# Two-layer trunk: mixers, cross-attention and sixteen-expert feed-forward

A Trainium2 kernel in raw Bass, and a series of changes to it. Each change is traced through the code, then its result is given.

The kernel runs a trunk of `L` = 2 layers over 256 tokens, each layer made of several sequence mixers, a merge, cross-attention and a loop over 16 experts. TensorE fills the eight PSUM banks, ScalarE and VectorE evacuate and transform them, and GpSimd loads the layer's parameters, computes parts of the scan and adds the merged branches. Every engine runs its own loop over layers, and semaphores order them: `done` increments a name, and `need` waits for `l * per + k`, so counts run on from layer to layer. GpSimd starts a layer's parameter loads behind `layer_done`. In the expert loop `gu_ev`, `he_ready`, `dn_mm` and `dn_ev` pass banks and `heT` between TensorE and VectorE, with `gu_ev` and `dn_ev` given a head start of 4.

## The inputs

The reference program's inputs, by name, type and shape:

~~~text
x: float32 [1, 256, 1024]
mem: float32 [1, 256, 1024]
positions: int32 [1, 256]
norm_mix: float32 [2, 1024]
w_in: float32 [2, 1024, 6840]
conv_w: float32 [2, 3, 256]
conv_b: float32 [2, 256]
gla_a_up: float32 [2, 16, 256]
gla_a_b: float32 [2, 256]
gla_norm: float32 [2, 256]
s5_lambda_re: float32 [2, 16, 64]
s5_lambda_im: float32 [2, 16, 64]
s5_log_dt: float32 [2, 16]
s5_b_re: float32 [2, 16, 64, 16]
s5_b_im: float32 [2, 16, 64, 16]
s5_c_re: float32 [2, 16, 16, 64]
s5_c_im: float32 [2, 16, 16, 64]
s5_d: float32 [2, 256]
s5_w_glu: float32 [2, 256, 256]
s5_b_glu: float32 [2, 256]
w_branch: float32 [2, 4, 256, 1024]
w_out: float32 [2, 1024, 1024]
norm_cross: float32 [2, 1024]
w_cq: float32 [2, 1024, 512]
w_ckv: float32 [2, 1024, 1024]
w_co: float32 [2, 512, 1024]
norm_ffn: float32 [2, 1024]
w_route_group: float32 [2, 1024, 4]
b_route_group: float32 [2, 4]
w_route_expert: float32 [2, 1024, 16]
b_route_expert: float32 [2, 16]
w_e_gate: float32 [2, 16, 1024, 512]
w_e_up: float32 [2, 16, 1024, 512]
w_e_down: float32 [2, 16, 512, 1024]
norm_mem: float32 [1024]
norm_final: float32 [1024]
~~~

## The kernel

This version passes the check below. Parts that the changes do not touch are left out, as marked.

~~~python
from contextlib import ExitStack
import numpy as np
import concourse.bass as bass
from concourse import mybir
ALU = mybir.AluOpType
ACT = mybir.ActivationFunctionType
F32 = mybir.dt.float32
I32 = mybir.dt.int32
AX = mybir.AxisListType.X
P = 128
D = 1024
S = 256
TB = S // P
KD = D // P
L = 2
EPS = 1e-6
W = 256
PI = float(np.pi)
C_H, C_B, C_C = 0, 256, 512
G_Q, G_K, G_V, G_R, G_A = 768, 1024, 1280, 1536, 1792
S_U, D_Q, D_K, D_V, I_Q, I_K, I_W, GATES = 1808, 2064, 2320, 2384, 2448, 2704, 2736, 2744
NS = 3
SLOT = KD * 512
N_EXP = 16
TOPK = 64
NEG = -1.0e30
TAKEN = -3.0e38
DENSE = ["m5", "m3", "m1", "m2", "m4", "m0", "g0", "g1", "g2", "g3", "ckv0", "ckv1", "br01",
         "g4", "g5", "g6", "g7", "br23", "wo0", "wo1", "cq", "co"]
MIX_COLS = {"m5": (D_K, GATES), "m3": (S_U, D_K), "m1": (C_C, G_K), "m2": (G_K, G_R),
            "m4": (G_R, S_U), "m0": (C_H, C_C)}
ND = len(DENSE)
NCH = ND + 3 * N_EXP
PER = dict(
# ... lines 35 to 47 left out
def bc(ap, shape):
    return ap.broadcast_to(shape)
def trunk(nc, T, out):
    with ExitStack() as ctx:
        def sb(name, shape, dt=F32):
            return ctx.enter_context(nc.sbuf_tensor(name, shape, dt))
        sems = {}
        def sem(name):
            if name not in sems:
                sems[name] = ctx.enter_context(nc.semaphore(name))
            return sems[name]
        bank = [ctx.enter_context(nc.psum_tensor(f"bank{i}", [P, 512], F32)) for i in range(8)]
# ... lines 60 to 136 left out
        E = sb("E", [P, 2, 8, S])
# ... lines 138 to 164 left out
            def __init__(self, eng, name):
                self.e, self.name, self.n, self.l, self.base = eng, name, 0, None, 0
                self.own = sem(name + "_steps")
            def link(self, ins):
                ins.then_inc(self.own, 1)
                self.n += 1
                self.e.wait_ge(self.own, self.base + self.n)
                if self.name in ("pool", "pe"):
                    self.settle()
            def enter(self, l, stride):
                self.l, self.before, self.stride = l, self.n, stride
                self.base, self.n = l * stride + self.n, 0
            def leave(self):
                assert self.n < self.stride, (self.name, self.n)
                self.e.sem_inc(self.own, self.stride - self.n)
                self.base, self.n, self.l = L * self.stride + self.before, 0, None
            def done(self, ins, name, times=1):
                ins.then_inc(sem(name), 1)
                produced[name] = produced.get(name, 0) + times
            def need(self, name, k):
                per = PER[name]
                l = self.l if self.l is not None else L
                self.e.wait_ge(sem(name), l * per + k)
                if self.name == "pool" or self.name == "sp":
                    self.settle()
            def settle(self):
                self.e.sem_inc(sem("settled"), 1)
# ... lines 192 to 205 left out
            def k_tiles(ap):
                return ap.rearrange("o (p k) n -> p (o k) n", p=P)
# ... lines 208 to 227 left out
        def slot(s, k, n):
            return ring[:, s, 0:k * n].rearrange("p (k n) -> p k n", n=n)
# ... lines 230 to 250 left out
        def _(pe):
# ... lines 252 to 254 left out
            def chunk(i):
                s = slot_of[i]
                pe.wait_ge(ld[s], q.l * (16 * loads[s]) + 16 * nth[i])
                return s
            def tokens_major(dst, src, w, nk):
                for k in range(nk):
                    ins = mm(dst, src(k), w(k), start=(k == 0), stop=(k == nk - 1))
                return ins
            def transposes(need_h):
                for t in range(TB):
                    need_h(t)
                    if t == 0:
                        continue
                    for j in range(4):
                        for k in (2 * j, 2 * j + 1):
                            for tb in range(TB):
                                ins = tr(bank[4 + j][:, (k % 2) * S + tb * P:(k % 2) * S + tb * P + P],
                                         h[:, tb, k::KD], ident[:])
                        q.done(ins, "tp_mm")
# ... lines 274 to 284 left out
            with pe.Fori(0, L) as l:
# ... lines 286 to 289 left out
                def feature_major(dst, s, n, c0, m=P, src=hT):
                    w = slot(s, KD, n)
                    for k in range(KD):
                        ins = mm(dst, w[:, k, c0:c0 + m], src[:, k, :], start=(k == 0), stop=(k == KD - 1))
                    return ins
                def token_major(dst, s, n, c0, c1, tb, src=hT):
                    w = slot(s, KD, n)
                    for k in range(KD):
                        ins = mm(dst, src[:, k, tb * P:tb * P + P], w[:, k, c0:c1], start=(k == 0), stop=(k == KD - 1))
                    return ins
# ... lines 300 to 304 left out
                def used(ins):
                    pass
# ... lines 307 to 448 left out
                for n in (0, 2, 1):
# ... lines 450 to 452 left out
                    for hd in range(4):
                        ins = mm(bank[4][64 * (hd % 2):64 * (hd % 2) + 64, n * P + (hd // 2) * 64:n * P + (hd // 2) * 64 + 64],
                                 ketok[r:r + 64, n // 2, hd * 64:hd * 64 + 64], gv[r:r + 64, n // 2, hd * 64:hd * 64 + 64],
                                 start=True, stop=True)
                q.done(ins, "u_mm")
                gates(3)
                q.need("st_ready", 1)
                q.need("dl_ev", 1)
                for tb in range(TB):
                    for hd in range(4):
                        c = slice(hd * 64, hd * 64 + 64)
                        mm(bank[4 + tb][:, c], attm[:, tb, hd, :], gv[:, tb, c], start=(hd == 0), stop=False,
                           skip_group_check=True)
                    for half in range(2):
                        n = 2 * tb + half
                        if n == 0:
                            continue
                        for hp in range(2):
                            ins = mm(bank[4 + tb][64 * half:64 * half + 64, hp * P:hp * P + P],
                                     gq[:, hp, n * 64:n * 64 + 64], state[:, n - 1, hp, :],
                                     start=False, stop=(half == 1 and hp == 1), skip_group_check=True)
                    q.done(ins, "o_mm")
                q.need("p_ready", 1)
                q.need("dl_ev", 3)
                for u, b in ((0, 6), (1, 7), (2, 4)):
                    if b == 4:
                        q.need("o_done", 1)
                    for hd in range(4):
                        src = dl[:, 0, hd * P:hd * P + P] if u == 0 else \
                            dl[:, 1:3].rearrange("p a (g s) -> p (a g) s", s=S)[:, hd, (u - 1) * P:u * P]
                        ins = tr(bank[b][:, hd * P:hd * P + P], src, ident[:])
                    q.done(ins, "pt_mm")
                q.need("pt_ev", 3)
                for hd in range(4):
                    r = 64 * (hd % 2)
                    c = (hd // 2) * S
                    mm(bank[5][r:r + 64, c:c + P], dt_[:, 0, 64:128], pT[:, 0, hd, :], start=True, stop=True)
                    mm(bank[5][r:r + 64, c + P:c + S], dt_[:, 0, 64:128], pT[:, 1, hd, :], start=True, stop=False)
                    ins = mm(bank[5][r:r + 64, c + P:c + S], dt_[:, 1, 64:128], pT[:, 2, hd, :], start=False, stop=True)
                q.done(ins, "od_mm")
                for j in range(2):
# ... lines 494 to 496 left out
                def cross_keys():
                    s = chunk(DENSE.index("ckv0"))
                    for b in range(2):
                        q.need("gate_ev", 5 + b)
                        for j in range(2):
                            ins = feature_major(bank[b][:, j * S:j * S + S], s, 512, (2 * b + j) * P, src=memT)
                        q.done(ins, "ckv_mm")
                    q.need("ckv_mm", 2)
                    pe.sem_inc(sem("used"), 1)
                def cross_values():
                    s = chunk(DENSE.index("ckv1"))
                    for tb in range(TB):
                        q.need("gate_ev", 7 + tb)
                        q.done(token_major(bank[2 + tb][:], s, 512, 0, 512, tb, src=memT), "ckv_mm")
                    q.need("ckv_mm", 4)
                    pe.sem_inc(sem("used"), 1)
                def drive(t):
                    b = (4, 7)[t % 2]
                    r = 32 * (t % 4)
                    if t >= 2:
                        q.need("bu_ev", t - 1)
                    for ri in range(2):
                        ins = mm(bank[b][:, ri * S:ri * S + S], bT[r:r + 32, ri, t // 4, :], uT[r:r + 32, t // 4, :],
                                 start=True, stop=True)
                    q.done(ins, "bu_mm")
                def read_out(t):
                    r = 32 * (t % 4)
                    q.need("xs", t + 1)
                    if t == 0:
                        q.need("od_ev", 1)
                    for ri in range(2):
                        ins = mm(bank[5][r:r + 32, (t // 4) * S:(t // 4) * S + S], cT[:, ri, t // 4, r:r + 32],
                                 xb[:, t % 2, ri, :], start=(ri == 0), stop=(ri == 1))
                    q.done(ins, "yk")
# ... lines 531 to 546 left out
                def merge(i):
                    src = (yaT, ybT, ycT, ydT)[i]
                    s = slot_of[DENSE.index("br01" if i < 2 else "br23")]
                    w = slot(s, 4, D)
                    for tb in range(TB):
                        for nh in range(2):
# ... lines 553 to 555 left out
                            elif i == 2:
                                q.need("gate_ev", 13 + tb * 2 + nh)
                            else:
                                q.need("mg_ev", n - 3)
                            for j in range(2):
# ... lines 561 to 575 left out
                merge(3)
                q.need("glu_ev", 2) if False else None
                q.need("mg_add", 16)
                transposes(lambda t: None)
                q.need("tp_v", 4)
                q.need("tp_a", 4)
                for nh in range(2):
                    i = DENSE.index(f"wo{nh}")
                    s = chunk(i)
                    for tb in range(TB):
                        if nh == 0:
                            q.need("mg_ev", 13 + tb)
                        else:
                            q.need("mg_ev", 15 + tb)
                        q.done(token_major(bank[2 * nh + tb][:], s, 512, 0, 512, tb), "wo_mm")
# ... lines 591 to 603 left out
                for tb in range(TB):
                    for hd in range(4):
                        ins = mm(bank[4 + 2 * tb + hd // 2][:, (hd % 2) * S:(hd % 2) * S + S],
                                 qTx[:, hd, tb * P:tb * P + P], kTx[:, hd, :], start=True, stop=True)
                        if hd % 2:
                            q.done(ins, "cl_mm")
# ... lines 610 to 645 left out
                with pe.Fori(0, N_EXP) as e:
                    for j in range(2):
                        pe.wait_ge(ld[e_slot[j]], l * (16 * loads[e_slot[j]]) + e * 16 + 16 * nth[ND + j])
                        w = slot(e_slot[j], KD, 512)
                        for ft in range(4):
                            if j == 0:
                                pe.wait_ge(sem("gu_ev"), l * 64 + e * 4 + ft + 1)
                            for k in range(KD):
                                ins = mm(bank[ft][:, j * S:j * S + S], w[:, k, ft::4], hT[:, k, :],
                                         start=(k == 0), stop=(k == KD - 1))
                            if j == 1:
# ... lines 657 to 664 left out
                    for tb in range(TB):
                        for nh in range(2):
                            b = tb * 2 + nh
                            pe.wait_ge(sem("dn_ev"), l * 64 + e * 4 + b + 1)
                            for ft in range(4):
                                ins = mm(bank[4 + b][:], heT[:, ft, tb * P:tb * P + P], w[:, ft, nh * 512:nh * 512 + 512],
                                         start=(ft == 0), stop=(ft == 3))
                            ins.then_inc(sem("dn_mm"), 1)
                    pe.wait_ge(sem("dn_mm"), l * 64 + e * 4 + 4)
                    pe.sem_inc(sem("used"), 1)
                q.leave()
        @block.scalar
        def _(act):
            q = Order(act, "act")
            A = nc.scalar.activation
            def copy(dst, src, **kw):
                return A(dst, src, ACT.Copy, **kw)
# ... lines 682 to 693 left out
            def norm_stats(u):
                for tb in range(TB):
                    q.done(A(kTx_junk(u), x[:, tb, :], ACT.Square, accum_out=st[:, 0, tb:tb + 1]), "sumsq")
                    q.need("sumsq", 2 * u + tb + 1)
                q.need("meansq", u + 1)
                q.done(A(st[:, 2, :], st[:, 1, :], ACT.Sqrt), "root")
            def kTx_junk(u):
                return h[:, 1, :]
            def norm_evacuate(u, g):
                for j in (1, 3):
                    q.need("tp_mm", 4 * u + j + 1)
                    for i in range(2):
                        k = 2 * j + i
                        ins = A(hT[:, k, :], bank[4 + j][:, i * S:i * S + S], ACT.Copy, scale=g_fm[:, g, k:k + 1])
                    q.done(ins, "tp_a")
            with act.Fori(0, L) as l:
# ... lines 710 to 732 left out
                for n, (dst, b) in enumerate(((qTd, 4), (kTd, 5), (qiT, 6))):
                    q.need("sa_mm", n + 1)
                    q.done(copy(flat(dst), bank[b][:]), "sa_ev")
                def gate(g):
                    i = (g // 2) % 2
                    for tb in range(TB):
                        q.need("gate_mm", 2 * g + tb + 1)
                        if g == 4 and tb == 0:
                            q.need("mg_add", 8)
                        q.done(A(gs[:, tb, i, (g % 2) * 512:(g % 2) * 512 + 512], bank[2 * (g % 2) + tb][:], ACT.Sigmoid), "gate_ev")
                q.need("mix_ev", 9)
                q.done(A(flat(gr), flat(gr), ACT.Silu), "sr")
                q.need("ls_in", 1)
                q.link(A(flat(zb), flat(za), ACT.Abs))
                q.link(A(flat(zb), flat(zb), ACT.Exp, scale=-1.0))
                q.done(A(flat(zb), flat(zb), ACT.Ln, bias=1.0), "ls_ex")
                gate(0)
                for n in range(8):
                    q.need("ix_mm", n + 1)
                    if n >= 2:
                        q.need("ix_acc", n - 1)
                    c = slice(0, 2 * S if n < 4 else 2 * P)
                    q.done(A(rl[:, n % 2, c], bank[4 + n % 4][:, c], ACT.Relu), "ix_ev")
                gate(1)
                q.need("gla_cum", 1)
                A(flat(eb), flat(za), ACT.Exp, scale=1.0 / 16)
                A(flat(en), flat(za), ACT.Exp, scale=-1.0 / 16)
                q.done(A(flat(ke), flat(zb), ACT.Exp, scale=1.0 / 16), "gla_exp")
                q.need("bt_mm", 1)
                q.done(copy(bT[:].rearrange("p a b c -> p (a b c)"), bank[7][:]), "bc_ev")
                q.need("ct_mm", 1)
                q.done(copy(cT[:].rearrange("p a b c -> p (a b c)"), bank[6][:]), "bc_ev")
                gate(2)
                q.need("ketok_mm", 1)
                q.done(copy(flat(ketok), bank[6][:]), "ketok_ev")
                gate(3)
                for tb in range(TB):
                    q.need("mx", tb + 1)
                    for hd in range(4):
                        v = dl[:, 0, hd * P:hd * P + P] if tb == 0 else \
                            dl[:, 1:3].rearrange("p a (g s) -> p (a g) s", s=S)[:, hd, :]
                        ins = A(v, v, ACT.Exp, bias=dstat[:, 0, tb, hd:hd + 1], accum_out=dstat[:, 1, tb, hd:hd + 1])
                    q.done(ins, "ex")
                for tb in range(TB):
# ... lines 777 to 828 left out
                with act.Fori(0, N_EXP) as e:
                    for ft in range(4):
                        act.wait_ge(sem("gu_mm"), l * 64 + e * 4 + ft + 1)
                        act.wait_ge(sem("gu_ev"), l * 64 + e * 4 + ft + 1)
                        A(sg[:, ft, :], bank[ft][:, 0:S], ACT.Silu).then_inc(sem("gu_sg"), 1)
                act.wait_ge(sem("dn_ev"), l * 64 + 64 + 4)
                q.leave()
# ... lines 836 to 840 left out
        def _(pool):
            q = Order(pool, "pool")
            g = nc.gpsimd
            def load(dst, src, name):
                pool.dma_start(dst, src, allow_slow_non_contiguous=True).then_inc(sem(name), 16)
            load(h[:], T["mem"].rearrange("o (t p) n -> p (o t) n", p=P), "mem_loaded")
            load(pos_i[:], T["positions"].rearrange("o (t p) -> p (o t)", p=P), "pos_loaded")
            load(g_fm[:, 3, :], T["norm_mem"].rearrange("(p k) -> p k", p=P), "gm_loaded")
            q.link(g.memset(ident[:], 0.0))
            g.affine_select(out=ident[:], in_=ident[:], compare_op=ALU.not_equal, fill=1.0, base=0,
                            pattern=[[-1, P]], channel_multiplier=1).then_inc(sem("ident_ready"), 1)
            q.link(g.memset(gla_mask[:], 1.0))
            q.link(g.affine_select(out=gla_mask[:], in_=gla_mask[:], compare_op=ALU.is_ge, fill=0.0, base=0,
                                   pattern=[[1, P]], channel_multiplier=-1))
            q.link(g.affine_select(out=gla_mask[:, 64:128], in_=gla_mask[:, 64:128], compare_op=ALU.is_ge, fill=0.0,
                                   base=-64, pattern=[[0, 64]], channel_multiplier=1))
            q.link(g.memset(cneg[:], 0.0))
            q.link(g.affine_select(out=cneg[:], in_=cneg[:], compare_op=ALU.is_ge, fill=NEG, base=0,
                                   pattern=[[-1, P]], channel_multiplier=1))
            q.link(g.memset(scan_keep[:], 1.0))
            q.link(g.memset(scan_keep[:].rearrange("p (c j) -> p c j", j=64)[:, :, 0], 0.0))
            q.link(g.memset(mask_b[0:64, 0:1], 1.0))
            q.link(g.memset(mask_b[64:128, 0:1], 0.0))
            q.link(g.memset(mask_b[0:64, 1:2], 0.0))
            q.link(g.memset(mask_b[64:128, 1:2], 1.0))
            g.memset(junk[:], 0.0)
            g.iota(mc_i[:], pattern=[[0, 1]], base=0, channel_multiplier=1).then_inc(sem("masks_ready"), 1)
            with pool.Fori(0, L) as l:
                q.enter(l, 256)
                pool.wait_ge(sem("layer_done"), l + 1)
                one = bass.ds(l, 1)
                fm = lambda t: t[one].rearrange("o (p k) -> p (o k)", p=P)
                jp = lambda t: t[one].rearrange("o (j p) -> p (o j)", p=P)
                def par(dst, src):
                    load(dst, src, "par_loaded")
                par(g_fm[:, 0, :], fm(T["norm_mix"]))
                for i, n in enumerate(("s5_lambda_re", "s5_lambda_im")):
                    par(lam[:, i, :], T[n][one].rearrange("o (t g) s -> (g s) (o t)", g=2))
                for g2 in range(2):
                    par(lam[64 * g2:64 * g2 + 64, 2, :],
                        T["s5_log_dt"][one].rearrange("o (t g) -> g (o t)", g=2)[g2:g2 + 1].broadcast_to([64, 8]))
                for i, n in enumerate(("s5_b_re", "s5_b_im")):
                    par(s5_b[:, i], T[n][one].rearrange("o (t g) s c -> (g s) (o t) c", g=2))
                for i, n in enumerate(("s5_c_re", "s5_c_im")):
                    par(s5_c[:, i], T[n][one].rearrange("o (a g) c s -> (g c) (o a) s", a=2))
                par(g_fm[:, 1, :], fm(T["norm_cross"]))
                par(g_fm[:, 2, :], fm(T["norm_ffn"]))
                par(conv_w[:], T["conv_w"][one].rearrange("o k (j p) -> p (o k) j", p=P))
                par(conv_b[:], jp(T["conv_b"]))
                par(a_up[:], T["gla_a_up"][one].rearrange("o r n -> r (o n)"))
                par(a_b[:], jp(T["gla_a_b"]))
# ... lines 892 to 905 left out
                while m < S:
                    for t0 in range(0, 8, 8):
                        mm_ = m
                        for r in range(2):
# ... lines 910 to 914 left out
                            if r == 0:
                                g.tensor_tensor(ta, E[:, 0, :, 0:mm_], wre, ALU.mult)
                                q.link(g.tensor_tensor(tb_, E[:, 1, :, 0:mm_], wim, ALU.mult))
                                q.link(g.tensor_tensor(E[:, 0, :, m:2 * m], ta, tb_, ALU.subtract))
                            else:
                                g.tensor_tensor(ta, E[:, 0, :, 0:mm_], wim, ALU.mult)
                                q.link(g.tensor_tensor(tb_, E[:, 1, :, 0:mm_], wre, ALU.mult))
# ... lines 922 to 947 left out
                    q.need("xs", t + 1)
                for n in range(16):
                    i, tb, nh = n // 4, (n // 2) % 2, n % 2
                    q.need("mg_ev", n + 1)
                    src = gs[:, tb, i % 2, nh * 512:nh * 512 + 512]
                    dst_ = h[:, tb, nh * 512:nh * 512 + 512]
                    if i == 0:
                        q.done(g.tensor_copy(dst_, src), "mg_add")
                    else:
                        q.need("mg_add", n - 3)
                        q.done(g.tensor_tensor(dst_, dst_, src, ALU.add), "mg_add")
                q.leave()
            pool.wait_ge(sem("dn_ev"), 4 + 64 * L)
            load(g_out, T["norm_final"].rearrange("(o n) -> o n", o=1).broadcast_to([P, D]), "go_loaded")
        @block.vector
        def _(dve):
            q = Order(dve, "dve")
            v = nc.vector
            flat = lambda t: t[:].rearrange("p a b -> p (a b)")
            flat3 = lambda t: t[:].rearrange("p a b c -> p (a b c)")
            link = q.link
            dve.sem_inc(sem("layer_done"), 1)
            dve.sem_inc(sem("gu_ev"), 4)
            dve.sem_inc(sem("dn_ev"), 4)
            dve.wait_ge(sem("m_sumsq"), 2)
            v.tensor_scalar(st[:, 1, :], st[:, 0, :], 1.0 / D, EPS, ALU.mult, ALU.add).then_inc(sem("m_meansq"), 1)
            inv = (500000.0 ** (-np.arange(8) * 0.125)).astype(np.float32)
            for i in range(8):
                v.memset(invf[:, i:i + 1], float(inv[i]))
            dve.wait_ge(sem("pos_loaded"), 16)
            link(v.tensor_copy(pos_f[:], pos_i[:]))
            link(v.tensor_tensor(ang[:], bc(pos_f[:].unsqueeze(2), [P, TB, 8]),
                                 bc(invf[:].unsqueeze(1), [P, TB, 8]), ALU.mult))
            def reduce_angle(a, r_sin, r_cos, t0, t1):
                magic = 1.5 * 2.0 ** 23
                c1 = 6.28125
                c2 = float(np.float32(2 * np.pi - c1)) if False else 0.0019350051879882812
                c3 = float(2 * np.pi - c1 - c2)
                link(v.tensor_scalar(t0, a, 1.0 / (2 * PI), magic, ALU.mult, ALU.add))
                link(v.tensor_scalar(t0, t0, magic, None, ALU.subtract))
                link(v.scalar_tensor_tensor(out=t1, in0=t0, scalar=-c1, in1=a, op0=ALU.mult, op1=ALU.add))
                link(v.scalar_tensor_tensor(out=t1, in0=t0, scalar=-c2, in1=t1, op0=ALU.mult, op1=ALU.add))
                link(v.scalar_tensor_tensor(out=t1, in0=t0, scalar=-c3, in1=t1, op0=ALU.mult, op1=ALU.add))
# ... lines 991 to 993 left out
            reduce_angle(ang[:].rearrange("p t f -> p (t f)"), rr[:, 0, :], rr[:, 1, :], rr[:, 2, :], rr[:, 3, :])
            dve.sem_inc(sem("ang_ready"), 1)
            dve.wait_ge(sem("masks_ready"), 1)
            link(v.tensor_scalar(mc_j[:], mc_i[:], 4, 1, ALU.logical_shift_right, ALU.bitwise_and))
            link(v.tensor_copy(mask_c[:, 1:2], mc_j[:]))
            link(v.tensor_scalar(mask_c[:, 0:1], mask_c[:, 1:2], -1.0, 1.0, ALU.mult, ALU.add))
            dve.wait_ge(sem("m_root"), 1)
            link(v.reciprocal(st[:, 3, :], st[:, 2, :]))
            for tb in range(TB):
                v.tensor_scalar(h[:, tb, :], h[:, tb, :], st[:, 3, tb:tb + 1], None, ALU.mult).then_inc(sem("m_h_ready"), 1)
            dve.wait_ge(sem("gm_loaded"), 16)
            for j in range(4):
                dve.wait_ge(sem("m_tp_mm"), j + 1)
                v.tensor_tensor(memT[:, 2 * j:2 * j + 2, :], bank[4 + j][:].rearrange("p (k s) -> p k s", k=2),
                                bc(g_fm[:, 3, 2 * j:2 * j + 2].unsqueeze(2), [P, 2, S]), ALU.mult).then_inc(sem("m_tp_v"), 1)
            dve.wait_ge(sem("rope_ready"), 2)
            def norm_h(u):
                q.need("sumsq", 2 * u + 2)
                q.done(v.tensor_scalar(st[:, 1, :], st[:, 0, :], 1.0 / D, EPS, ALU.mult, ALU.add), "meansq")
                q.need("root", u + 1)
                link(v.reciprocal(st[:, 3, :], st[:, 2, :]))
                for tb in range(TB):
                    q.done(v.tensor_scalar(h[:, tb, :], x[:, tb, :], st[:, 3, tb:tb + 1], None, ALU.mult), "h_ready")
            def norm_evacuate(u, g):
                for j in (0, 2):
                    q.need("tp_mm", 4 * u + j + 1)
                    q.done(v.tensor_tensor(hT[:, 2 * j:2 * j + 2, :], bank[4 + j][:].rearrange("p (k s) -> p k s", k=2),
                                           bc(g_fm[:, g, 2 * j:2 * j + 2].unsqueeze(2), [P, 2, S]), ALU.mult), "tp_v")
            def top_k(w):
                for i in range(TOPK // 8):
                    q.settle()
                    link(v.max(top8[:], w))
                    q.settle()
                    link(v.match_replace(w, top8[:], w, TAKEN))
            def rope(t, half, step, n):
                a, b = t[:, :, :, 0:half], t[:, :, :, half:2 * half]
                cos = bc(rope_cs[:, 0, :, ::step].unsqueeze(2), [P, TB, n, half])
                sin = bc(rope_cs[:, 1, :, ::step].unsqueeze(2), [P, TB, n, half])
                r = [rp[:, i, :, 0:n * half].rearrange("p t (n f) -> p t n f", n=n) for i in range(4)]
                v.tensor_tensor(r[0], a, cos, ALU.mult)
                v.tensor_tensor(r[1], b, sin, ALU.mult)
                v.tensor_tensor(r[2], b, cos, ALU.mult)
                link(v.tensor_tensor(r[3], a, sin, ALU.mult))
                v.tensor_tensor(a, r[0], r[1], ALU.subtract)
                link(v.tensor_tensor(b, r[2], r[3], ALU.add))
            with dve.Fori(0, L) as l:
# ... lines 1040 to 1051 left out
                q.need("tp_mm", 4)
                dve.sem_inc(sem("h_free"), 1)
                link(v.tensor_tensor(s_(10), s_(2), s_(9), ALU.mult))
                link(v.tensor_tensor(s_(11), s_(2), s_(8), ALU.mult))
# ... lines 1056 to 1069 left out
                fi = bc(s_(14).unsqueeze(2), [P, 8, 16])
                t4 = [rl[:, 0, i * 128:i * 128 + 128].rearrange("p (t c) -> p t c", t=8) for i in range(4)]
                v.tensor_tensor(t4[0], s5_b[:, 0], fr, ALU.mult)
                v.tensor_tensor(t4[1], s5_b[:, 1], fi, ALU.mult)
# ... lines 1074 to 1085 left out
                rope(dt_[:, :, 0:64].unsqueeze(2), 8, 1, 1)
                rope(dt_[:, :, 128:384].rearrange("p t (n d) -> p t n d", n=8), 4, 2, 8)
                rope(dt_[:, :, 384:416].unsqueeze(2), 4, 2, 1)
                v.tensor_copy(kk[:], bc(dt_[:, :, 0:64].unsqueeze(2), [P, TB, 2, 64]))
                v.tensor_scalar(w16[:], dt_[:, :, 416:424], 0.0625, None, ALU.mult)
                q.done(v.tensor_copy(ki4[:], bc(dt_[:, :, 384:416].unsqueeze(2), [P, TB, 4, 32])), "rope")
                q.need("la_mm", 1)
                for j in range(2):
                    ins = v.tensor_scalar(za[:, j, :], bank[7][:, j * S:j * S + S], a_b[:, j:j + 1], None, ALU.add)
                q.link(ins)
                q.done(v.memset(s_(19), 0.0), "la_ev")
                dve.sem_inc(sem("ls_in"), 1)
                q.need("ls_ex", 1)
                link(v.scalar_tensor_tensor(out=zb[:], in0=za[:], scalar=0.0, in1=zb[:], op0=ALU.min, op1=ALU.subtract))
                for j in range(2):
                    ins = v.tensor_tensor_scan(out=za[:, j, :], data0=scan_keep[:], data1=zb[:, j, :], initial=0.0,
                                               op0=ALU.mult, op1=ALU.add)
                link(ins)
                zc = za[:].rearrange("p a (c j) -> p (a c) j", j=64)
                q.done(v.tensor_tensor(zb[:].rearrange("p a (c j) -> p (a c) j", j=64),
                                       bc(zc[:, :, 63:64], [P, 8, 64]), zc, ALU.subtract), "gla_cum")
                for n in range(8):
                    q.need("ix_ev", n + 1)
                    blk = 1 if n < 4 else 0
                    wide = S if n < 4 else P
                    acc = isc[:, 1:3, :].rearrange("p a s -> p (a s)") if n < 4 else isc[:, 0, :]
                    for i in range(2):
                        hd = n % 4 + 4 * i
                        src = rl[:, n % 2, i * wide:i * wide + wide]
                        if hd == 0:
                            link(v.tensor_scalar(acc, src, w16[:, blk, 0:1], None, ALU.mult))
                        else:
                            ins = v.scalar_tensor_tensor(out=acc, in0=src, scalar=w16[:, blk, hd:hd + 1], in1=acc,
                                                         op0=ALU.mult, op1=ALU.add)
                            if i == 0:
                                link(ins)
                    q.done(ins, "ix_acc")
                    q.need("ix_acc", n + 1)
                q.need("gla_exp", 1)
                q.need("mix_ev", 8)
                link(v.scalar_tensor_tensor(out=gq[:], in0=gq[:], scalar=0.125, in1=eb[:], op0=ALU.mult, op1=ALU.mult))
                link(v.tensor_tensor(en[:], en[:], gk[:], ALU.mult))
                q.done(v.tensor_tensor(ke[:], ke[:], gk[:], ALU.mult), "gla_qk")
                for blk in range(2):
                    d_ = isc[:, 2 * blk, :]
                    link(v.tensor_tensor(d_, d_, cneg[:], ALU.add))
                    w_ = isc[:, 0, :] if blk == 0 else isc[:, 1:3, :].rearrange("p a s -> p (a s)")
                    top_k(w_)
                    link(v.tensor_scalar(w_, w_, TAKEN, NEG, ALU.not_equal, ALU.mult))
                    link(v.tensor_tensor(d_, d_, cneg[:], ALU.add))
                for tb in range(TB):
                    q.need("att_mm", tb + 1)
                    if tb == 0:
                        q.need("bc_ev", 2)
                    q.done(v.tensor_tensor(attm[:, tb], bank[4 + tb][:].rearrange("p (h s) -> p h s", h=4),
                                           bc(gla_mask[:].unsqueeze(1), [P, 4, P]), ALU.mult), "att_ev")
                for u in range(3):
                    q.need("dl_mm", u + 1)
                    n, wide = (4, P) if u == 0 else (2, S)
                    bias = isc[:, 0, :] if u == 0 else isc[:, 1:3, :].rearrange("p a s -> p (a s)")
                    q.done(v.scalar_tensor_tensor(out=dl[:, u].rearrange("p (h s) -> p h s", h=n),
                                                  in0=bank[5 + u][:].rearrange("p (h s) -> p h s", h=n), scalar=0.125,
                                                  in1=bc(bias.unsqueeze(1), [P, n, wide]), op0=ALU.mult, op1=ALU.add),
                           "dl_ev")
                q.need("dl_ev", 3)
                q.done(v.tensor_reduce(dstat[:, 0, 0, :], dl[:, 0].rearrange("p (h s) -> p h s", h=4), AX, ALU.max,
                                       negate=True), "mx")
                q.done(v.tensor_reduce(dstat[:, 0, 1, :], dl[:, 1:3].rearrange("p a (g s) -> p (a g) s", s=S), AX, ALU.max,
                                       negate=True), "mx")
                q.need("u_mm", 1)
                link(v.memset(rl[:], 0.0))
                for n in range(3):
                    for i in range(2):
                        r = slice(64 * i, 64 * i + 64)
                        if n == 0:
                            v.tensor_copy(state[r, 0, :, r], bank[4][r, 0:P].rearrange("p (h e) -> p h e", h=2))
# ... lines 1162 to 1167 left out
                    if n:
                        link(ins)
                    else:
                        link(v.memset(s_(19), 0.0))
                q.done(v.memset(s_(19), 0.0), "st_ready")
# ... lines 1173 to 1195 left out
                for t in range(8):
# ... lines 1197 to 1199 left out
                    link(v.tensor_tensor(pq[:, 1], bu, bc(E[:, 1:2, t, :], [P, 2, S]), ALU.mult))
                    dve.sem_inc(sem("bu_ev"), 1)
                    v.tensor_tensor(zi[:, 0, :], pq[:, 0, 0, :], pq[:, 1, 1, :], ALU.add)
                    link(v.tensor_tensor(zi[:, 1, :], pq[:, 0, 1, :], pq[:, 1, 0, :], ALU.subtract))
# ... lines 1204 to 1242 left out
                for n in (0, 2):
                    q.need("cpt_mm", n + 1)
                    ins = v.tensor_copy(pTx[:, n // 2, 0:2, :].rearrange("p a b -> p (a b)"), bank[n][:])
                    if n == 0:
                        ins.then_inc(sem("cpt_v"), 1)
                    else:
                        ins.then_inc(sem("cpt_v"), 1)
                q.need("cpt_v", 2)
                q.need("cpt_a", 2)
                dve.sem_inc(sem("cpt_ev"), 4)
                for n in range(4):
                    tb, nh = n // 2, n % 2
# ... lines 1255 to 1261 left out
                link(v.tensor_tensor(rt[:], bank[0][:, 0:40].rearrange("p (t n) -> p t n", t=2),
                                     bc(b_rt[:].unsqueeze(1), [P, TB, 20]), ALU.add))
                dve.sem_inc(sem("rt_e1"), 1)
                def first_max(vals, mx, eq, run, hot):
                    link(v.tensor_reduce(mx[:, :, 0], vals, AX, ALU.max))
                    link(v.tensor_tensor(eq, vals, bc(mx[:, :, 0:1], [P, TB, 4]), ALU.is_equal))
                    for tb in range(TB):
                        link(v.tensor_tensor_scan(out=run[:, tb, :], data0=ones4[:], data1=eq[:, tb, :], initial=0.0,
                                                  op0=ALU.mult, op1=ALU.add))
                    link(v.scalar_tensor_tensor(out=hot, in0=run, scalar=1.0, in1=eq, op0=ALU.is_equal, op1=ALU.mult))
# ... lines 1272 to 1279 left out
                first_max(r_(8), r_(0), r_(3), r_(4), r_(9))
                link(v.tensor_tensor(r_(6), r_(8), bc(r_(0)[:, :, 0:1], [P, TB, 4]), ALU.subtract))
                dve.sem_inc(sem("rt_x1"), 1)
                link(v.scalar_tensor_tensor(out=r_(8), in0=r_(9), scalar=NEG, in1=r_(8), op0=ALU.mult, op1=ALU.add))
                first_max(r_(8), r_(0), r_(3), r_(4), r_(10))
                q.need("rt_x2", 1)
                link(v.tensor_tensor(r_(9), r_(9), r_(10), ALU.add))
                link(v.tensor_tensor(r_(7), r_(7), r_(9), ALU.mult))
                link(v.tensor_reduce(r_(0)[:, :, 0], r_(7), AX, ALU.add))
                link(v.tensor_reduce(r_(0)[:, :, 1], r_(2), AX, ALU.add))
                link(v.tensor_tensor(r_(0)[:, :, 2], r_(0)[:, :, 0], r_(0)[:, :, 1], ALU.mult))
                link(v.reciprocal(r_(0)[:, :, 3], r_(0)[:, :, 2]))
                link(v.tensor_tensor(r_(7), r_(7), bc(r_(0)[:, :, 3:4], [P, TB, 4]), ALU.mult))
                for tb in range(TB):
                    link(v.tensor_tensor(comb[:, tb], bc(r_(5)[:, tb, :].unsqueeze(2), [P, 4, 4]),
                                         bc(r_(7)[:, tb, :].unsqueeze(1), [P, 4, 4]), ALU.mult))
                q.settle()
                combf = comb[:].rearrange("p t g e -> p t (g e)")
                with dve.Fori(0, N_EXP) as e:
                    for ft in range(4):
                        dve.wait_ge(sem("gu_sg"), l * 64 + e * 4 + ft + 1)
                        v.tensor_tensor(heT[:, ft, :], sg[:, ft, :], bank[ft][:, S:2 * S],
                                        ALU.mult).then_inc(sem("he_ready"), 1)
                    dve.wait_ge(sem("he_ready"), l * 64 + e * 4 + 4)
                    dve.sem_inc(sem("gu_ev"), 4)
                    for b in range(4):
                        tb, nh = b // 2, b % 2
                        dve.wait_ge(sem("dn_mm"), l * 64 + e * 4 + b + 1)
                        xv = x[:, tb, nh * 512:nh * 512 + 512]
                        v.scalar_tensor_tensor(out=xv, in0=bank[4 + b][:], scalar=combf[:, tb, bass.ds(e, 1)], in1=xv,
                                               op0=ALU.mult, op1=ALU.add).then_inc(sem("dn_ev"), 1)
                    dve.wait_ge(sem("dn_ev"), l * 64 + e * 4 + 8)
                dve.sem_inc(sem("layer_done"), 1)
                q.leave()
            dve.wait_ge(sem("f_sumsq"), 2)
            v.tensor_scalar(st[:, 1, :], st[:, 0, :], 1.0 / D, EPS, ALU.mult, ALU.add).then_inc(sem("f_meansq"), 1)
            dve.wait_ge(sem("f_root"), 1)
            link(v.reciprocal(st[:, 3, :], st[:, 2, :]))
            dve.wait_ge(sem("go_loaded"), 16)
            for tb in range(TB):
                v.scalar_tensor_tensor(out=h[:, tb, :], in0=x[:, tb, :], scalar=st[:, 3, tb:tb + 1], in1=g_out,
                                       op0=ALU.mult, op1=ALU.mult).then_inc(sem("out_ready"), 1)
        for name, n in produced.items():
            if name in PER and PER[name] != n and name not in ("used",):
                print("semaphore", name, "produced", n, "said", PER[name])
N_PAR = 23
for _n, _k in dict(h_free=1, rt_x2=1, cpt_v=2, cpt_a=2, settled=0).items():
    PER[_n] = _k
_INS = ['x', 'mem', 'positions', 'norm_mix', 'w_in', 'conv_w', 'conv_b', 'gla_a_up', 'gla_a_b', 'gla_norm',
# ... lines 1329 to 1332 left out
def kernel(**inputs):
# ... lines 1334 to 1337 left out
    for name in _INS:
        a = np.ascontiguousarray(inputs[name])
        arrays["in_" + name] = a
        T[name] = nc.dram_tensor("in_" + name, a.shape, mybir.dt.from_np(a.dtype), kind="ExternalInput").ap()
    out = nc.dram_tensor("out", (1, S, D), F32, kind="ExternalOutput").ap()
# ... lines 1343 to 1346 left out
~~~

## The check

Each version is built for the chip and then run in the instruction-level simulator with its race detector on. The run must end, and the outputs must be finite and agree with the reference within bounds. A version can fail by a data race (a PSUM bank conflict among them), a semaphore race, a deadlock, NaN or inf, wrong values, a read of memory that it has not written, or a refusal by the build. The simulator fills memory that was never written with NaN and refuses most reads of bytes that still belong to an earlier tile.

## Change 1, to the kernel above

~~~diff
--- before.py
+++ after.py
@@ -1104,20 +1104,20 @@
                 zc = za[:].rearrange("p a (c j) -> p (a c) j", j=64)
                 q.done(v.tensor_tensor(zb[:].rearrange("p a (c j) -> p (a c) j", j=64),
                                        bc(zc[:, :, 63:64], [P, 8, 64]), zc, ALU.subtract), "gla_cum")
-                for n in range(8):
+                for n in range(6):
                     q.need("ix_ev", n + 1)
                     blk = 1 if n < 4 else 0
                     wide = S if n < 4 else P
                     acc = isc[:, 1:3, :].rearrange("p a s -> p (a s)") if n < 4 else isc[:, 0, :]
-                    for i in range(2):
-                        hd = n % 4 + 4 * i
+                    for i in range(512 // wide):
+                        hd = (n * 2 if n < 4 else (n - 4) * 4) + i
                         src = rl[:, n % 2, i * wide:i * wide + wide]
                         if hd == 0:
                             link(v.tensor_scalar(acc, src, w16[:, blk, 0:1], None, ALU.mult))
                         else:
                             ins = v.scalar_tensor_tensor(out=acc, in0=src, scalar=w16[:, blk, hd:hd + 1], in1=acc,
                                                          op0=ALU.mult, op1=ALU.add)
-                            if i == 0:
+                            if i < 512 // wide - 1:
                                 link(ins)
                     q.done(ins, "ix_acc")
                     q.need("ix_acc", n + 1)
~~~

The change shortens VectorE's indexer accumulation from eight passes to six, taking two heads per pass in the first block and four in the second, with consecutive head numbers. Two things are to be checked: whether every slice of `rl` that VectorE reads holds the current pass's scores for the head whose `w16` weight multiplies it, and whether the `ix_ev` and `ix_acc` counts agree across engines and layers.

ScalarE's loop is untouched: for `n >= 4` it writes `rl[:, n % 2, c]` with `c` = 0:256. VectorE's new passes 4 and 5 read four slices of 128, up to column 512, so slices 2 and 3 hold what passes 2 and 3 left. The weights also move: pass 1 now applies heads 2 and 3 to scores that belonged to heads 1 and 5. These are wrong values, but values are compared only after the run ends.

VectorE now adds 6 to `ix_acc` per layer. `need` waits for `l * per + k`, and `per` for `ix_acc` stays 8, the count the eight-pass loop produced. In layer 0 the largest demand is 6, at ScalarE's `n` = 7 and in VectorE's own last pass, and it is met.

In layer 1 ScalarE's first Relu needs no `ix_acc`, so VectorE's pass 0 runs and brings the count to 7. Its own `q.need("ix_acc", n + 1)` then wants 9. Only VectorE's later passes increment `ix_acc`, and they stand behind this wait. ScalarE at `n` = 2 also wants 9. Neither can move.

Verdict: it deadlocks.

Result: the version deadlocked.

~~~text
DeadlockException: Deadlock detected!
simulate(): machine quiescent with 10 timeline(s) still parked — deadlock:
  Core 0: DVE waits for an instruction of its own.
  The program has branches, so an instruction said to be still to come may never run.
  Core 0: DVE is stuck at I-2947 (RegisterAlu, just before kernel.py:1118): ix_acc (Sem198) is 7 and must be >= 9. DVE I-2944 (TensorScalarPtr, kernel.py:1118) adds 1 on each pass of its loop, and DVE is stuck in that loop at I-2947; 5 more instructions would add to it.
  Core 0: PL is stuck at I-2372 (EventSemaphore, just before kernel.py:944): z_out (Sem227) is 8 and must be >= 9. DVE I-3305 (TensorScalarPtr, kernel.py:1207) adds 1 on each pass of its loop, and DVE is stuck in that loop at I-2947; 7 more instructions would add to it.
[cut]
~~~

## Change 2, to the kernel above

~~~diff
--- before.py
+++ after.py
@@ -751,8 +751,7 @@
                     q.need("ix_mm", n + 1)
                     if n >= 2:
                         q.need("ix_acc", n - 1)
-                    c = slice(0, 2 * S if n < 4 else 2 * P)
-                    q.done(A(rl[:, n % 2, c], bank[4 + n % 4][:, c], ACT.Relu), "ix_ev")
+                    q.done(A(rl[:, n % 2, :], bank[4 + n % 4][:], ACT.Relu), "ix_ev")
                 gate(1)
                 q.need("gla_cum", 1)
                 A(flat(eb), flat(za), ACT.Exp, scale=1.0 / 16)
@@ -867,7 +866,8 @@
             g.iota(mc_i[:], pattern=[[0, 1]], base=0, channel_multiplier=1).then_inc(sem("masks_ready"), 1)
             with pool.Fori(0, L) as l:
                 q.enter(l, 256)
-                pool.wait_ge(sem("layer_done"), l + 1)
+                if True:
+                    pool.wait_ge(sem("layer_done"), l)
                 one = bass.ds(l, 1)
                 fm = lambda t: t[one].rearrange("o (p k) -> p (o k)", p=P)
                 jp = lambda t: t[one].rearrange("o (j p) -> p (o j)", p=P)
@@ -966,7 +966,6 @@
             flat = lambda t: t[:].rearrange("p a b -> p (a b)")
             flat3 = lambda t: t[:].rearrange("p a b c -> p (a b c)")
             link = q.link
-            dve.sem_inc(sem("layer_done"), 1)
             dve.sem_inc(sem("gu_ev"), 4)
             dve.sem_inc(sem("dn_ev"), 4)
             dve.wait_ge(sem("m_sumsq"), 2)
~~~

The change makes ScalarE's Relu evacuate the whole bank on every indexer pass, lowers GpSimd's `layer_done` wait to `l`, and removes VectorE's opening `layer_done` increment. Two things are to be checked: whether all 512 columns of `bank[4 + n % 4]` are written and free to read when each Relu runs, and whether every waiter on `layer_done` still gets the count that separates two layers.

For `n < 4` the old slice already was 0:512, so TensorE has written every column of banks 4 to 7 by pass 3. Passes 4 to 7 return to the same four banks. The Trainium skill's PSUM page states that bytes a matmul does not write keep their data and stay readable, so columns 256:512 are defined. The next fills of these banks are evacuated whole, from `bank[4 + tb][:]`, `bank[6][:]` and `bank[7][:]`. They overwrite columns 0:256 too, and so already had to follow the Relu's `ix_ev`.

In `rl`, `q.need("ix_acc", n - 1)` puts VectorE's pass `n - 2` before the wider write. VectorE reads only 0:256 in passes 4 to 7, so the extra columns enter no sum.

VectorE now increments `layer_done` only at the end of a layer, after its last `dn_ev` wait. GpSimd needs 0 in layer 0, where the loads have no earlier layer to follow, and 1 in layer 1, which is exactly the end of layer 0. The former counts 1 and 2 separated the same points.

Verdict: it passes the check.

Result: the version passed the check.

## Change 3, on top of change 2

~~~diff
--- before.py
+++ after.py
@@ -751,7 +751,8 @@
                     q.need("ix_mm", n + 1)
                     if n >= 2:
                         q.need("ix_acc", n - 1)
-                    q.done(A(rl[:, n % 2, :], bank[4 + n % 4][:], ACT.Relu), "ix_ev")
+                    c = slice(0, 2 * S if n < 4 else 2 * P)
+                    q.done(A(rl[:, n % 2, c], bank[4 + n % 4][:, c], ACT.Relu), "ix_ev")
                 gate(1)
                 q.need("gla_cum", 1)
                 A(flat(eb), flat(za), ACT.Exp, scale=1.0 / 16)
@@ -1297,6 +1298,8 @@
                 with dve.Fori(0, N_EXP) as e:
                     for ft in range(4):
                         dve.wait_ge(sem("gu_sg"), l * 64 + e * 4 + ft + 1)
+                        if ft == 0:
+                            dve.wait_ge(sem("dn_mm"), l * 64 + e * 4)
                         v.tensor_tensor(heT[:, ft, :], sg[:, ft, :], bank[ft][:, S:2 * S],
                                         ALU.mult).then_inc(sem("he_ready"), 1)
                     dve.wait_ge(sem("he_ready"), l * 64 + e * 4 + 4)
~~~

The change restores the Relu's narrower column slice for the later indexer passes and adds a VectorE wait on `dn_mm` before each expert's first write of `heT`. Two things are to be checked: whether the slice `c` covers exactly the columns of `rl` that VectorE reads on each pass, and whether `dn_mm` can reach `l * 64 + e * 4` before VectorE must write `heT` for that expert.

VectorE reads `rl[:, n % 2, i * wide:i * wide + wide]` for `i` = 0 and 1. With `wide` = 256 in passes 0 to 3 that is columns 0:512, and with `wide` = 128 in passes 4 to 7 it is 0:256. The slice `c` ends at `2 * S` = 512 and `2 * P` = 256 in the same passes, so it covers exactly what is read. VectorE takes `q.need("ix_ev", n + 1)` before reading. ScalarE takes `q.need("ix_acc", n - 1)` before reusing a half of `rl`, so pass `n - 2` has finished with it.

TensorE increments `dn_mm` 4 times per expert and 64 times per layer. The new wait asks for 0 at the first expert of layer 0. At a later expert it asks for `l * 64 + e * 4`, which is what VectorE's preceding pass reached at `b` = 3, namely `(e - 1) * 4 + 4` above the layer's base. At layer 1's first expert it asks for 64, reached at expert 15 of layer 0. VectorE has already seen each value when it arrives, so the wait holds nothing up.

Verdict: it passes the check.

Result: the version passed the check.

## Change 4, on top of change 3

~~~diff
--- before.py
+++ after.py
@@ -1298,8 +1298,6 @@
                 with dve.Fori(0, N_EXP) as e:
                     for ft in range(4):
                         dve.wait_ge(sem("gu_sg"), l * 64 + e * 4 + ft + 1)
-                        if ft == 0:
-                            dve.wait_ge(sem("dn_mm"), l * 64 + e * 4)
                         v.tensor_tensor(heT[:, ft, :], sg[:, ft, :], bank[ft][:, S:2 * S],
                                         ALU.mult).then_inc(sem("he_ready"), 1)
                     dve.wait_ge(sem("he_ready"), l * 64 + e * 4 + 4)
~~~

The change removes VectorE's wait on `dn_mm` that stood before the first `heT` write of each expert. Two things are to be checked: whether the waits on `dn_mm` and `dn_ev` at the end of one expert's pass order TensorE's reads of `heT` before the next expert's writes, and whether the same ordering holds from one layer's last expert to the next layer's first.

TensorE reads `heT` in four groups of four matmuls per expert, and the last matmul of each group increments `dn_mm`. The Trainium skill's TensorE page states that matmuls complete in program order, so the fourth increment follows all sixteen reads. VectorE waits for `l * 64 + e * 4 + b + 1`, which at `b` = 3 is `l * 64 + e * 4 + 4`. It then waits for `dn_ev` at `l * 64 + e * 4 + 8`, the head start of 4 plus its own increments. The next expert's `heT` writes follow these waits in VectorE's program. The removed wait at expert `e + 1` asked for `l * 64 + (e + 1) * 4`, the same number as the one at `b` = 3.

The counts are not reset between layers. In expert 15 of layer 0 VectorE's last `dn_mm` wait is for 15 × 4 + 4 = 64, and the removed wait at layer 1's first expert asked for 64. At the first expert of layer 0 it asked for 0. Every write of `heT` therefore still follows the preceding expert's reads.

Verdict: it passes the check.

Result: the version passed the check.
